# A change to a kernel

A Trainium2 kernel in raw Bass for eight cores. Each change is traced through the code before it is run; then its result is given, and at the end why.

## The reference

~~~python
import jax, jax.numpy as jnp
from jax import lax
import numpy as np
D_MODEL = 1024
BATCH = 16
SEQ = 4096
DEPTH = 1
DEC_BATCH = 16
DEC_SEQ = 16
PAST_LEN = 1024
CHUNK = 64
N_HEADS = 16
N_KV_HEADS = 4
HEAD_DIM = 64
Q_GROUP = N_HEADS // N_KV_HEADS
WINDOW = 128
WINDOW_CHUNKS = WINDOW // CHUNK
ATTN_W = N_HEADS * HEAD_DIM
KV_W = N_KV_HEADS * HEAD_DIM
GMLP_CHUNK = 128
GMLP_GROUPS = 4
GMLP_W = D_MODEL
GMLP_GW = GMLP_W // GMLP_GROUPS
D_FF = ((8 * D_MODEL // 3 + 255) // 256) * 256
IN_W = ATTN_W + 2 * KV_W + 2 * GMLP_W + 2 * D_MODEL
EPS = 1e-6
NEG_INF = -1e30
kernel_name = "chunk_causal_swa_sink_gmlp_hybrid_step"
def rms_norm(x, g):
    xf = x.astype(jnp.float32)
    y = xf * lax.rsqrt(jnp.mean(xf * xf, axis=-1, keepdims=True) + EPS)
    return (y * g.astype(jnp.float32)).astype(x.dtype)
def layer_norm(x, g, b):
    xf = x.astype(jnp.float32)
    mu = jnp.mean(xf, axis=-1, keepdims=True)
    xc = xf - mu
    y = xc * lax.rsqrt(jnp.mean(xc * xc, axis=-1, keepdims=True) + EPS)
    return (y * g.astype(jnp.float32) + b.astype(jnp.float32)).astype(x.dtype)
def sink_attention(q, k, v, sinks, mask):
    s = jnp.einsum('...qhgd,...khd->...hgqk', q, k).astype(jnp.float32) * (HEAD_DIM ** -0.5)
    if mask is not None:
        s = jnp.where(mask, s, NEG_INF)
    sk = sinks.astype(jnp.float32)[:, :, None, None]
    m = jnp.maximum(jnp.max(s, axis=-1, keepdims=True), sk)
    p = jnp.exp(s - m)
    denom = jnp.sum(p, axis=-1, keepdims=True) + jnp.exp(sk - m)
    p = (p / denom).astype(v.dtype)
    return jnp.einsum('...hgqk,...khd->...qhgd', p, v)
def attn_prompt(q, k, v, sinks):
    B, S = q.shape[:2]
    nc = S // CHUNK
    pad = WINDOW_CHUNKS * CHUNK
    qc = q.reshape(B, nc, CHUNK, N_KV_HEADS, Q_GROUP, HEAD_DIM)
    kp = jnp.pad(k, ((0, 0), (pad, 0), (0, 0), (0, 0))).reshape(B, nc + WINDOW_CHUNKS, CHUNK, N_KV_HEADS, HEAD_DIM)
    vp = jnp.pad(v, ((0, 0), (pad, 0), (0, 0), (0, 0))).reshape(B, nc + WINDOW_CHUNKS, CHUNK, N_KV_HEADS, HEAD_DIM)
    kb = jnp.concatenate([kp[:, i:i + nc] for i in range(WINDOW_CHUNKS + 1)], axis=2)
    vb = jnp.concatenate([vp[:, i:i + nc] for i in range(WINDOW_CHUNKS + 1)], axis=2)
    kpos = jnp.arange(nc)[:, None] * CHUNK - pad + jnp.arange((WINDOW_CHUNKS + 1) * CHUNK)[None, :]
    mask = (kpos >= 0)[:, None, None, None, :]
    o = sink_attention(qc, kb, vb, sinks, mask)
    return o.reshape(B, S, ATTN_W)
def attn_sample(q, k, v, cache_k, cache_v, sinks):
    B, T = q.shape[:2]
    kc = jnp.concatenate([cache_k, k], axis=1)
    vc = jnp.concatenate([cache_v, v], axis=1)
    o = sink_attention(q.reshape(B, T, N_KV_HEADS, Q_GROUP, HEAD_DIM), kc, vc, sinks, None)
    w = cache_k.shape[1]
    return o.reshape(B, T, ATTN_W), kc[:, -w:], vc[:, -w:]
def spatial_gate(u, v, w_s, b_s):
    L = v.shape[-3]
    wm = jnp.tril(w_s[:, :L, :L])
    mix = jnp.einsum('gts,...sgc->...tgc', wm, v) + b_s[:, :L].T[:, :, None]
    return u * mix
def trunk_layer(x, n_pre_mix, n_post_mix, n_pre_ffn, n_post_ffn, w_in, sinks, ln_g, ln_b, w_s, b_s,
                w_attn_proj, w_gmlp_proj, w_out, w_ffn_in, w_ffn_out, cache_k, cache_v):
    B, T, _ = x.shape
    h = rms_norm(x, n_pre_mix)
    z = h @ w_in
    offs = np.cumsum([ATTN_W, KV_W, KV_W, 2 * GMLP_W, D_MODEL])
    q, k, v, zg, ga, gb = jnp.split(z, offs, axis=-1)
    k = k.reshape(B, T, N_KV_HEADS, HEAD_DIM)
    v = v.reshape(B, T, N_KV_HEADS, HEAD_DIM)
    if cache_k is None:
        a = attn_prompt(q, k, v, sinks)
        new_k, new_v = k[:, -WINDOW:], v[:, -WINDOW:]
    else:
        a, new_k, new_v = attn_sample(q, k, v, cache_k, cache_v, sinks)
    u, gv = jnp.split(jax.nn.gelu(zg), 2, axis=-1)
    gv = layer_norm(gv, ln_g, ln_b)
    if cache_k is None:
        shp = (B, T // GMLP_CHUNK, GMLP_CHUNK, GMLP_GROUPS, GMLP_GW)
    else:
        shp = (B, T, GMLP_GROUPS, GMLP_GW)
    bm = spatial_gate(u.reshape(shp), gv.reshape(shp), w_s, b_s).reshape(B, T, GMLP_W)
    merged = jax.nn.sigmoid(ga) * (a @ w_attn_proj) + jax.nn.sigmoid(gb) * (bm @ w_gmlp_proj)
    x = x + rms_norm(merged @ w_out, n_post_mix)
    h2 = rms_norm(x, n_pre_ffn)
    g, up = jnp.split(h2 @ w_ffn_in, 2, axis=-1)
    x = x + rms_norm((jax.nn.silu(g) * up) @ w_ffn_out, n_post_ffn)
    return x, new_k, new_v, gv
def setup_inputs(seed: int = 0) -> dict:
    key = jax.random.key(seed)
    ks = jax.random.split(key, 20)
    cache_w = min(WINDOW, PAST_LEN)
    nrm = lambda k, shp, s: jax.random.normal(k, shp, jnp.float32) * s
    return {
        "x_prompt": nrm(ks[0], (BATCH, SEQ, D_MODEL), 1.0),
        "x_sample": nrm(ks[1], (DEC_BATCH, DEC_SEQ, D_MODEL), 1.0),
        "cache_attn_k": nrm(ks[2], (DEPTH, DEC_BATCH, cache_w, N_KV_HEADS, HEAD_DIM), 1.0),
        "cache_attn_v": nrm(ks[3], (DEPTH, DEC_BATCH, cache_w, N_KV_HEADS, HEAD_DIM), 1.0),
        "norm_pre_mix": 1.0 + nrm(ks[4], (DEPTH, D_MODEL), 0.05),
        "norm_post_mix": 1.0 + nrm(ks[5], (DEPTH, D_MODEL), 0.05),
        "norm_pre_ffn": 1.0 + nrm(ks[6], (DEPTH, D_MODEL), 0.05),
        "norm_post_ffn": 1.0 + nrm(ks[7], (DEPTH, D_MODEL), 0.05),
        "w_in": nrm(ks[8], (DEPTH, D_MODEL, IN_W), D_MODEL ** -0.5),
        "attn_sinks": nrm(ks[9], (DEPTH, N_KV_HEADS, Q_GROUP), 1.0),
        "gmlp_ln_g": 1.0 + nrm(ks[10], (DEPTH, GMLP_W), 0.05),
        "gmlp_ln_b": nrm(ks[11], (DEPTH, GMLP_W), 0.02),
        "gmlp_w_s": nrm(ks[12], (DEPTH, GMLP_GROUPS, GMLP_CHUNK, GMLP_CHUNK), GMLP_CHUNK ** -0.5),
        "gmlp_b_s": 1.0 + nrm(ks[13], (DEPTH, GMLP_GROUPS, GMLP_CHUNK), 0.1),
        "w_attn_proj": nrm(ks[14], (DEPTH, ATTN_W, D_MODEL), ATTN_W ** -0.5),
        "w_gmlp_proj": nrm(ks[15], (DEPTH, GMLP_W, D_MODEL), GMLP_W ** -0.5),
        "w_out": nrm(ks[16], (DEPTH, D_MODEL, D_MODEL), D_MODEL ** -0.5),
        "w_ffn_in": nrm(ks[17], (DEPTH, D_MODEL, 2 * D_FF), D_MODEL ** -0.5),
        "w_ffn_out": nrm(ks[18], (DEPTH, D_FF, D_MODEL), D_FF ** -0.5),
    }
def reference(x_prompt, x_sample, cache_attn_k, cache_attn_v, norm_pre_mix, norm_post_mix, norm_pre_ffn,
              norm_post_ffn, w_in, attn_sinks, gmlp_ln_g, gmlp_ln_b, gmlp_w_s, gmlp_b_s, w_attn_proj,
              w_gmlp_proj, w_out, w_ffn_in, w_ffn_out):
    xp, xs = x_prompt, x_sample
    kp_l, vp_l, ks_l, vs_l, gs_l = [], [], [], [], []
    for l in range(DEPTH):
        w = (norm_pre_mix[l], norm_post_mix[l], norm_pre_ffn[l], norm_post_ffn[l], w_in[l], attn_sinks[l],
             gmlp_ln_g[l], gmlp_ln_b[l], gmlp_w_s[l], gmlp_b_s[l], w_attn_proj[l], w_gmlp_proj[l], w_out[l],
             w_ffn_in[l], w_ffn_out[l])
        xp, kp, vp, _ = trunk_layer(xp, *w, None, None)
        xs, ks, vs, gvs = trunk_layer(xs, *w, cache_attn_k[l], cache_attn_v[l])
        kp_l.append(kp); vp_l.append(vp); ks_l.append(ks); vs_l.append(vs); gs_l.append(gvs)
    return (xp, xs, jnp.stack(kp_l), jnp.stack(vp_l), jnp.stack(ks_l), jnp.stack(vs_l), jnp.stack(gs_l))
~~~

## The kernel

This version passes the check below. Parts that the changes do not touch are left out, as marked.

~~~python
import numpy as np
from contextlib import ExitStack
import concourse.bass as bass
import concourse.mybir as mybir
from concourse.bass_utils import run_bass_kernel_spmd
F32 = mybir.dt.float32
BF16 = mybir.dt.bfloat16
AF = mybir.ActivationFunctionType
ALU = mybir.AluOpType
AX = mybir.AxisListType
PE, ACT, DVE, POOL, SP = "pe", "act", "dve", "pool", "sp"
ENGS = [PE, ACT, DVE, POOL, SP]
EIDX = {e: i for i, e in enumerate(ENGS)}
D = 1024
# ... lines 15 to 27 left out
class MK:
# ... lines 29 to 40 left out
    def _deps(self, reads, writes, eng=None):
# ... lines 42 to 60 left out
    def _add(self, eng, emit, reads, writes, dma_sem=None):
# ... lines 62 to 125 left out
    def dma(self, eng, sem, out, in_, reads=(), writes=(), transpose=False):
        def emit(e):
            if transpose:
                return e.dma_start_transpose(out=out, in_=in_)
            return e.dma_start(out=out, in_=in_)
        return self._add(eng, emit, list(reads), list(writes), dma_sem=sem)
    def finish(self):
        nc = self.nc
        with ExitStack() as st:
            esem = {e: st.enter_context(nc.semaphore("s_" + e)) for e in ENGS}
# ... lines 136 to 179 left out
def build_program(n_prompt_tiles=16):
    nc = bass.Bass("TRN2", target_bir_lowering=False)
    dt_in = lambda name, shape: nc.dram_tensor(name, list(shape), F32, kind="ExternalInput").ap()
# ... lines 183 to 185 left out
    ck = dt_in("ck", [2, 128, 256])
    cv = dt_in("cv", [2, 128, 256])
# ... lines 188 to 214 left out
    with ExitStack() as st:
        sb = lambda name, shape, dt: st.enter_context(nc.sbuf_tensor(name, list(shape), dt))
# ... lines 217 to 220 left out
        big = sb("big", [128, 48, 512], BF16)
        C_H, C_U, C_Q, C_ACT, C_GA, C_GB, C_MG = 0, 8, 16, 24, 24, 32, 40
# ... lines 223 to 228 left out
        gvf = sb("gvf", [128, 2, D], F32)
        gvn = sb("gvn", [128, 2, D], BF16)
        y0 = sb("y0", [128, 4, 512], F32)
        PT = y0[:].bitcast(BF16).rearrange("p a (c n) -> p (a c) n", c=2)
        dent = sb("dent", [128, 2, 512], F32)
        junk = sb("junk", [128, D], BF16)
        hst = sb("hst", [128, 2, D], BF16)
        tmpf = sb("tmpf", [128, 4, 512], F32)
        kvo = tmpf[:, 0, :]
        stt = sb("stt", [128, 208], F32)
        gS = sb("gS", [128, 4, D], F32)
        lng = sb("lng", [128, D], F32)
        lnb = sb("lnb", [128, D], F32)
# ... lines 242 to 253 left out
        Vc = sb("Vc", [128, 2, 256], BF16)
        ckb = sb("ckb", [128, 2, 256], BF16)
        banks = [st.enter_context(nc.psum_tensor("ps%d" % i, [128, 512], F32)) for i in range(8)]
        pT_b = 0
        pTv = banks[pT_b][:].bitcast(BF16)
        def BK(t, c0, c1, bl):
            return [(t["bk"], c, b) for c in range(c0, c1) for b in bl]
# ... lines 261 to 281 left out
        def act(out, in_, func, reads, writes, scale=1.0, accum_out=None):
            if accum_out is None:
                m.op(ACT, lambda e: e.activation(out=out, in_=in_, func=func, scale=scale), reads=reads, writes=writes)
            else:
                m.op(ACT, lambda e: e.activation(out=out, in_=in_, func=func, scale=scale, accum_out=accum_out),
                     reads=reads, writes=writes)
        def tcopy(eng, out, in_, reads, writes):
            if eng == ACT:
                m.op(eng, lambda e: e.activation(out=out, in_=in_, func=AF.Copy), reads=reads, writes=writes)
            else:
                m.op(eng, lambda e: e.tensor_copy(out=out, in_=in_), reads=reads, writes=writes)
        def tt(eng, out, in0, in1, op, reads, writes):
            m.op(eng, lambda e: e.tensor_tensor(out=out, in0=in0, in1=in1, op=op), reads=reads, writes=writes)
        def ts(eng, out, in0, s1, s2, op0, op1, reads, writes):
            if s2 is None:
                m.op(eng, lambda e: e.tensor_scalar(out=out, in0=in0, scalar1=s1, scalar2=None, op0=op0),
                     reads=reads, writes=writes)
            else:
                m.op(eng, lambda e: e.tensor_scalar(out=out, in0=in0, scalar1=s1, scalar2=s2, op0=op0, op1=op1),
                     reads=reads, writes=writes)
        def stt_op(eng, out, in0, scalar, in1, op0, op1, reads, writes):
            m.op(eng, lambda e: e.scalar_tensor_tensor(out=out, in0=in0, scalar=scalar, in1=in1, op0=op0, op1=op1),
                 reads=reads, writes=writes)
# ... lines 305 to 330 left out
        def wload(own, key, s):
# ... lines 332 to 336 left out
            if n <= store_use[key]:
                m.dma(POOL, ("ring0", s), slot_v, f32_of[key], writes=[("ring", s)])
                if n == store_use[key]:
                    m.dma(SP, ("cvst", key), b16_of[key], slot_v, reads=[("ring", s)], writes=[key])
            else:
                m.dma(SP, ("ring", s), slot_v, b16_of[key], reads=[key], writes=[("ring", s)])
        def fill_ring():
            while loads and free_slots:
                own, key = loads.pop(0)
                wload(own, key, free_slots.pop(0))
        def getw(own, key):
            s = slot_of[(own, key)]
# ... lines 349 to 357 left out
        def ntmp():
            i = tmp_ctr[0] % 4
            tmp_ctr[0] += 1
            return i
        tms_ctr = [0]
        def wtmp(t):
            if t["sample"]:
                i = tms_ctr[0] % 4
                tms_ctr[0] += 1
                return tmps[:, i, :], ("tmps", i)
            i = ntmp()
            return tmpf[:, i, 0:t["N"]], ("tmpf", i)
# ... lines 370 to 375 stand in the diff
            else:
                act(out_ap, in_ap, AF.Sqrt, rkeys, wkeys)
                m.op(DVE, lambda e: e.reciprocal(out=out_ap, in_=out_ap), reads=wkeys, writes=wkeys)
        plan = []
        now = [0.0]
        def ev(t, fn):
            plan.append((t, len(plan), fn, None))
        def dense(unit, cost):
            plan.append((now[0], len(plan), unit[0], unit[1]))
            now[0] += cost
        def not_before(t):
            now[0] = max(now[0], t)
        UNIT = 1.71
        def xk(s):
            return [("xt", s, 0), ("xt", s, 1)]
        def xload(eng, t, b):
            s = t["xs"][b]
            src = xs[:, :] if t["sample"] else xp[t["seq"], t["t0"] + b * 128:t["t0"] + (b + 1) * 128, :]
            m.dma(eng, ("xld", s, eng), xt[0:t["P"], s, :], src, writes=xk(s))
        def norm_stats(t, b):
            P, s = t["P"], t["xs"][b]
            c = stat(1)
            act(junk[0:P, :], xt[0:P, s, :], AF.Square, xk(s), [("st", c), "junk"], accum_out=stt[0:P, c:c + 1])
            c2 = stat(2)
            ts(DVE, stt[0:P, c2:c2 + 1], stt[0:P, c:c + 1], float(D * EPS), None, ALU.add, None,
               [("st", c)], [("st", c2)])
            rsqrt_op(P, stt[0:P, c2 + 1:c2 + 2], stt[0:P, c2:c2 + 1], [("st", c2)], [("st", c2 + 1)])
            t["r"][b] = c2 + 1
        def norm_scale(t, b, gi):
            P, s, r = t["P"], t["xs"][b], t["r"][b]
            stt_op(DVE, hst[0:P, b % 2, :], xt[0:P, s, :], stt[0:P, r:r + 1], gS[0:P, gi, :], ALU.mult, ALU.mult,
                   xk(s) + [("st", r), ("gS", gi)], [("hst", b % 2)])
        def norm_T(t, b, c0):
            P = t["P"]
            if TQ[0] and not t["sample"] and not (t["last_prompt"] and c0 == C_U):
                m.dma(ACT, ("tr", c0, b), t["big"][:, c0:c0 + 8, b * P:(b + 1) * P], hst[0:P, b % 2, :],
                      reads=[("hst", b % 2)], writes=BK(t, c0, c0 + 8, (b,)), transpose=True)
                return
            for kc in range(8):
                m.op(PE, (lambda kc: lambda e: e.transpose(out=pTv[:, kc * P:(kc + 1) * P],
# ... lines 416 to 423 stand in the diff
                N = t["N"]
                wv, wk = getw(own, key)
                b_ = nb()
                for kc in range(8):
                    mm(b_, banks[b_][:, 0:N], wv[:, kc, c0:c0 + 128], t["big"][:, C_H + kc, 0:N], kc == 0, kc == 7,
                       [wk] + BK(t, C_H + kc, C_H + kc + 1, t["bl"]))
                evict(b_, N)
            return fn, (own, key)
        def ev_act(t, c, func, scale=1.0):
            return lambda b_, N: act(t["big"][:, c, 0:N], banks[b_][:, 0:N], func, [("ps", b_)], BK(t, c, c + 1, t["bl"]),
                                     scale=scale)
        def qkv_units(t):
            P, sample = t["P"], t["sample"]
            out = []
            for c in range(8):
                out.append(ws_unit(t, ("s_win", c // 4), 128 * (c % 4), ev_act(t, C_Q + c, AF.Copy)))
            for j in range(2):
                if sample:
                    f = (lambda j: lambda b_, N: tcopy(DVE, kTs[:, j, :], banks[b_][:, 0:32], [("ps", b_)],
                                                       [("kTs", j)]))(j)
                else:
                    f = (lambda j: lambda b_, N: tcopy(DVE, kT[:, j, 128:640], banks[b_][:, :], [("ps", b_)],
                                                       [("kT", sl, j) for sl in range(1, 5)]))(j)
                out.append(ws_unit(t, ("s_win", 2), 128 * j, f))
            own = t["own"]
            def v_unit(b):
                def fn():
                    wv, wk = getw(own, ("s_win", 2))
                    b_ = nb()
                    need_k = sample or (t["last"] and b == 3)
                    c0 = 0 if need_k else 256
                    for kc in range(8):
                        mm(b_, banks[b_][0:P, c0:512], t["big"][:, C_H + kc, b * P:(b + 1) * P], wv[:, kc, c0:512],
# ... lines 457 to 459 left out
                    if need_k:
# ... lines 461 to 463 left out
                        if sample:
                            for s in range(2):
                                for c, dst in ((0, ks), (256, vs)):
                                    m.dma(YQ[0], kvsem(), dst[s, 112:128, :], tmpf[16 * s:16 * s + 16, ki, c:c + 256],
                                          reads=[("tmpf", ki)])
                        else:
                            for c, dst in ((0, kp), (256, vp)):
                                m.dma(YQ[0], kvsem(), dst[t["seq"], :, :], kvo[:, c:c + 256], reads=[("tmpf", ki)])
                return fn, (own, ("s_win", 2))
            return out + [v_unit(b) for b in range(t["NB"])]
        def attn_S(t, n, b, tp, which):
            PP = (n % 2) * 4
            sample = t["sample"]
# ... lines 477 to 479 left out
            if sample:
                s_ = b
# ... lines 482 to 515 left out
        BO, BD = 3, 4
        def attn_PV(t, n, b, tp):
            PP = (n % 2) * 4
            sample = t["sample"]
            W = 64 if sample else 512
            NQ = 16 if sample else 128
            if sample:
                for half in range(2):
                    hs0 = half * 64
                    pp = PP + half * 2
                    vc0 = 128 * tp + 64 * half
                    P1 = PT[:, pp, 0:64]
                    P2 = PT[0:32, pp + 1, 0:64]
                    oo = banks[BO][hs0:hs0 + 64, 0:W]
                    od = banks[BD][hs0:hs0 + 64, 0:W]
                    mm(BO, oo, Vc[:, b, vc0:vc0 + 64], P1, True, False, [("Vc", b), ("PT", pp)])
                    mm(BO, oo, Vts[:, vc0:vc0 + 64], P2, False, True, ["Vts", ("PT", pp + 1)])
                    mm(BD, od, ones[:, 0:64], P1, True, False, ["ones", ("PT", pp)])
                    mm(BD, od, ones[0:32, 0:64], P2, False, True, ["ones", ("PT", pp + 1)])
            else:
                first = t["first"] and b == 0
                for bank_i in (BD, BO):
                    for which in ((1, 2) if not first else (2,)):
                        for half in range(2):
                            hs0 = half * 64
                            pp = PP + half * 2 + (which - 1)
                            vc0 = 128 * tp + 64 * half
                            slot = b if which == 1 else b + 1
                            lhs = Vt[:, slot, vc0:vc0 + 64] if bank_i == BO else ones[:, 0:64]
                            rk = [("Vt", slot), ("PT", pp)] if bank_i == BO else ["ones", ("PT", pp)]
                            mm(bank_i, banks[bank_i][hs0:hs0 + 64, :], lhs, PT[:, pp, :], which == 1 or first,
                               which == 2, rk)
            d_i = n % 2
            dv = dent[:, d_i, 0:W]
            esb = es2[:, 4 * tp:4 * tp + 4].unsqueeze(2).to_broadcast([128, 4, NQ])
# ... lines 551 to 556 stand in the diff
            m.op(DVE, lambda e: e.reciprocal(out=dv, in_=dv), reads=[("dent", n % 2, h)], writes=[("dent", n % 2, h)])
        def attn_fin(t, n, b, tp):
            sample = t["sample"]
            W = 64 if sample else 512
# ... lines 561 to 566 stand in the diff
               BK(t, C_Q + 4 * tp, C_Q + 4 * tp + 4, (0 if sample else b,)))
        def attn_cache(s):
            for j in range(2):
                m.op(PE, (lambda j: lambda e: e.transpose(out=pTv[:, j * 128:(j + 1) * 128],
                                                          in_=ckb[:, s, j * 128:(j + 1) * 128],
                                                          identity=ident[:]))(j),
                     reads=[("ckb", s), "ident"], writes=[("ps", pT_b)])
            tcopy(DVE, kTc[:, s, :, :], pTv[:, 0:256].rearrange("p (j t) -> p j t", j=2), [("ps", pT_b)],
                  [("kTc", s)])
        def plan_attn(t, t0, span, more=None):
            pairs = [(t, b, tp) for b in range(4) for tp in range(2)]
            if more is not None:
                extra = [(more, b, tp) for b in range(2) for tp in range(2)]
                pairs = [p for k in range(4) for p in (pairs[2 * k], pairs[2 * k + 1], extra[k])]
            cost = [0.35 if p[0]["sample"] else 1.0 for p in pairs] + [1.0]
            unit = span / sum(cost)
            a = t0
            for n in range(len(pairs) + 1):
                W = unit * cost[n]
                if n < len(pairs):
                    u, b, tp = pairs[n]
                    ev(a, (lambda u, n, b, tp: lambda: attn_S(u, n, b, tp, 1))(u, n, b, tp))
                    ev(a + 0.5 * W, (lambda u, n, b, tp: lambda: attn_S(u, n, b, tp, 2))(u, n, b, tp))
                if n > 0:
                    u, b, tp = pairs[n - 1]
                    k = n - 1
                    ev(a + 0.1 * W, (lambda u, n, b, tp: lambda: attn_PV(u, n, b, tp))(u, k, b, tp))
                    ev(a + 0.3 * W, (lambda u, n: lambda: attn_recip(u, n, 0))(u, k))
                    ev(a + 0.5 * W + 0.01, (lambda u, n: lambda: attn_recip(u, n, 1))(u, k))
                    ev(a + 0.75 * W, (lambda u, n, b, tp: lambda: attn_fin(u, n, b, tp))(u, k, b, tp))
                a += W
            end = t0 + span
            if not t["last_prompt"]:
                def carry():
                    tcopy(PX[0], kT[:, :, 0:128], kT[:, :, 512:640], [("kT", 4, 0), ("kT", 4, 1)],
                          [("kT", 0, 0), ("kT", 0, 1)])
                    tcopy(PX[0], Vt[:, 0, :], Vt[:, 4, :], [("Vt", 4)], [("Vt", 0)])
                ev(end, carry)
            return end
        def u_units(t):
            return [ws_unit(t, ("s_win", 3 + f // 4), 128 * (f % 4), ev_act(t, C_U + f, AF.Gelu_apprx_tanh))
                    for f in range(8)]
        def gv_unit(t, b, hh):
            own = t["own"]
            def fn():
                P = t["P"]
                wv, wk = getw(own, ("s_win", 5 + hh))
                b_ = nb()
                for kc in range(8):
                    mm(b_, banks[b_][0:P, :], t["big"][:, C_H + kc, b * P:(b + 1) * P], wv[:, kc, :], kc == 0, kc == 7,
                       [wk] + BK(t, C_H + kc, C_H + kc + 1, (b,)))
# ... lines 618 to 623 stand in the diff
            t["ln"][b] = c
            for hh in range(2):
                m.op(DVE, (lambda hh: lambda e: e.bn_stats(out=stt[0:P, c + 6 * hh:c + 6 * hh + 6],
                                                           in_=gvf[0:P, g, hh * 512:(hh + 1) * 512]))(hh),
                     reads=[("gvf", g, hh)], writes=[("st", c + 6 * hh)])
            m.op(DVE, lambda e: e.bn_aggr(out=stt[0:P, c + 12:c + 14], in_=stt[0:P, c:c + 12]),
                 reads=[("st", c), ("st", c + 6)], writes=[("st", c + 12)])
            ts(DVE, stt[0:P, c + 14:c + 15], stt[0:P, c + 13:c + 14], float(EPS), None, ALU.add, None,
               [("st", c + 12)], [("st", c + 14)])
            rsqrt_op(P, stt[0:P, c + 15:c + 16], stt[0:P, c + 14:c + 15], [("st", c + 14)], [("st", c + 15)])
        def ln_b_step(t, b):
            P, g, c = t["P"], b % 2, t["ln"][b]
            for hh in range(2):
                cs = slice(hh * 512, (hh + 1) * 512)
# ... lines 638 to 651 stand in the diff
            b_ = nb()
# ... lines 653 to 660 stand in the diff
                else:
                    mm(b_, o, lhs, WmT[:, j // 2, :], True, True, rk + ["WmT"])
            uk = BK(t, C_U + j0, C_U + j0 + nj, (b,))
            uv = t["big"][:, C_U + j0:C_U + j0 + nj, b * P:(b + 1) * P]
            pv = banks[b_][:, 0:nj * P]
            if sample:
                tt(DVE, uv, pv.rearrange("p (j t) -> p j t", j=nj), uv, ALU.mult, [("ps", b_)] + uk, uk)
                return
            ti = ntmp()
            tt(DVE, tmpf[:, ti, :].rearrange("p (g k t) -> p g k t", g=2, k=2),
# ... lines 671 to 677 stand in the diff
            ev(t0 + 2.0, lambda: ln_b_step(t, b))
            ev(sp, lambda: spatial(t, b, 0))
            if not t["sample"]:
                ev(sp + 1.5, lambda: spatial(t, b, 1))
            return sp + 1.6
        def gate_units(t):
            out = []
            for n in range(16):
                c = C_GA + n if n < 8 else C_GB + n - 8
                out.append(ws_unit(t, ("s_win", 7 + n // 4), 128 * (n % 4), ev_act(t, c, AF.Tanh, 0.5)))
            return out
        def merge_unit(t, f, second):
            own = t["own"]
            key = ("s_wgp" if second else "s_wap", f // 4)
            def fn():
                N = t["N"]
                j = f % 4
                wv, wk = getw(own, key)
                b_ = nb()
                c0 = C_U if second else C_Q
                for kc in range(8):
                    mm(b_, banks[b_][:, 0:N], wv[:, kc, j * 128:(j + 1) * 128], t["big"][:, c0 + kc, 0:N], kc == 0, kc == 7,
                       [wk] + BK(t, c0 + kc, c0 + kc + 1, t["bl"]))
                v1, k1 = wtmp(t)
                c = (C_GB if second else C_GA) + f
                stt_op(DVE, v1, t["big"][:, c, 0:N], 1.0, banks[b_][:, 0:N], ALU.add, ALU.mult,
                       [("ps", b_)] + BK(t, c, c + 1, t["bl"]), [k1])
                if not second:
                    t["m1"] = (v1, k1)
                else:
                    v0, k0 = t["m1"]
                    tt(PX[0], t["big"][:, C_MG + f, 0:N], v0, v1, ALU.add, [k0, k1],
                       BK(t, C_MG + f, C_MG + f + 1, t["bl"]))
            return fn, (own, key)
        def wout_unit(t, b, n):
            own = t["own"]
# ... lines 714 to 738 left out
        def pn_b(t, b):
            P, s, r = t["P"], t["xs"][b], t["r"][b]
            for n in range(2):
                b_ = t["wb"][(b, n)]
                t1 = ntmp()
                cs = slice(n * 512, (n + 1) * 512)
# ... lines 745 to 749 left out
        def ffn_units(t, i, jj):
            own = t["own"]
# ... lines 752 to 779 left out
        def fo_part(t, n, c, b):
            k0, k1 = FCH[c]
            own = t["own"]
# ... lines 783 to 805 left out
        def fo_fin(t, b, nx):
            P, s, r = t["P"], t["xs"][b], t["r"][b]
            yv, yk = y0_of(t, b)
            dst = ys[:, :] if t["sample"] else yp[t["seq"], t["t0"] + b * 128:t["t0"] + (b + 1) * 128, :]
            for n in range(2):
                cs = slice(n * 512, (n + 1) * 512)
                t1 = ntmp()
                if n == 0:
                    src, sk = yv, yk
                else:
                    src, sk = banks[t["wb"][b]][0:P, :], [("ps", t["wb"][b])]
                stt_op(DVE, tmpf[0:P, t1, :], src, stt[0:P, r:r + 1], gS[0:P, 3, cs], ALU.mult, ALU.mult,
                       sk + [("st", r), ("gS", 3)], [("tmpf", t1)])
                tt(PX[0] if n == 0 else DVE, tmpf[0:P, t1, :], xt[0:P, s, cs], tmpf[0:P, t1, :], ALU.add,
                   [("tmpf", t1), ("xt", s, n)], [("tmpf", t1)])
                m.dma(YQ[0], ("yst", t1, YQ[0]), dst[:, cs], tmpf[0:P, t1, :], reads=[("tmpf", t1)])
            held.discard(t["wb"][b])
            if nx is not None:
                zero_corners(2 * b, DVE)
                zero_corners(2 * b + 1, DVE)
                if nx["xs"]:
                    xload(YQ[0], nx, b)
        def zero_corners(pp, eng):
            Pv = PT[:, pp, :].rearrange("p (g q) -> p g q", g=4)
            ap = Pv[0:64, :, 64:128] if pp % 2 == 0 else Pv[64:128, :, 0:64]
            memset(eng, ap, 0.0, [("PT", pp)])
        tiles = []
        for i in range(n_prompt_tiles):
            t0 = (i % 8) * 512
            tiles.append(dict(sample=False, seq=i // 8, t0=t0, P=128, NB=4, N=512, bl=ALLB, first=t0 == 0,
                              last=t0 + 512 == SEQ, last_prompt=i == n_prompt_tiles - 1, big=big, bk="B",
                              xs=[(i % 2) * 4 + b for b in range(4)]))
        NT = len(tiles)
# ... lines 839 to 845 stand in the diff
            xload(SP, tiles[0], b)
        m.dma(SP, ("c_g", 0), gS[:, 0, :], g_in[0][0:1, :].partition_broadcast(128), writes=[("gS", 0)])
        xload(SP, smp, 0)
        memset(POOL, negh[:], -0.5, ["negh"])
        memset(POOL, ones[:], 1.0, ["ones"])
        memset(POOL, tri[:], 1.0, ["tri"])
        m.op(POOL, lambda e: e.affine_select(out=tri[:], in_=tri[:], pattern=[[-1, 128]],
                                             compare_op=ALU.is_equal, fill=0.0, base=0, channel_multiplier=1),
             reads=["tri"], writes=["tri"])
        tcopy(DVE, ident[:], tri[:], ["tri"], ["ident"])
        memset(POOL, msk[:], 1.0, ["msk"])
        m.op(POOL, lambda e: e.affine_select(out=msk[:, 0, :], in_=msk[:, 0, :], pattern=[[0, 64]],
                                             compare_op=ALU.is_ge, fill=0.0, base=15, channel_multiplier=-1),
             reads=["msk"], writes=["msk"])
        m.op(POOL, lambda e: e.affine_select(out=msk[:, 1, :], in_=msk[:, 1, :], pattern=[[0, 64]],
                                             compare_op=ALU.is_ge, fill=0.0, base=-16, channel_multiplier=1),
             reads=["msk"], writes=["msk"])
        memset(POOL, tri[:], 1.0, ["tri"])
        m.op(POOL, lambda e: e.affine_select(out=tri[:], in_=tri[:], pattern=[[1, 128]],
# ... lines 865 to 875 stand in the diff
        def consts_a():
            memset(DVE, w16, 0.0, [("gvf", 0, 1)])
            m.fence([SP], BK(tiles[0], C_H, C_H + 8, (3,)))
            m.dma(SP, "c_es", es[:], sinks[0:1, :].partition_broadcast(128), writes=["es"])
            m.dma(SP, "c_ws", wst, w_s[:, :, :], writes=[("gvf", 0, 0)])
            for s in range(2):
                m.dma(SP, ("c_w16", s), w16[16 * s:16 * s + 16, :, 16 * s:16 * s + 16], w_s[0:16, :, 0:16],
                      reads=[("gvf", 0, 1)], writes=[("w16", s)])
            m.dma(SP, "c_bs", bsB[:].rearrange("p g t -> p (g t)"), b_s[0:1, :].partition_broadcast(128), writes=["bsB"])
            m.dma(SP, "c_b16", b16, b_s16[0:1, :], writes=[("tmpf", 3)])
            m.dma(SP, "c_lng", lng[:], ln_g[0:1, :].partition_broadcast(128), writes=["lng"])
            m.dma(SP, "c_lnb", lnb[:], ln_b[0:1, :].partition_broadcast(128), writes=["lnb"])
        def consts_use():
            act(es[:], es[:], AF.Exp, ["es"], ["es"])
            tt(DVE, WmT[:], wst, tri[:].unsqueeze(1).to_broadcast([128, 4, 128]), ALU.mult,
               [("gvf", 0, 0), "tri"], ["WmT"])
            tt(DVE, WmT16[:], w16, tri[0:32, 0:32].unsqueeze(1).to_broadcast([32, 4, 32]), ALU.mult,
               [("gvf", 0, 1), ("w16", 0), ("w16", 1), "tri"], ["WmT16"])
            tcopy(DVE, bs16[0:1, :, :], b16.rearrange("p (g t) -> p g t", g=4), [("tmpf", 3)], ["bs16"])
            for tp_ in range(2):
                for hf in range(2):
                    tcopy(DVE, es2[64 * hf:64 * hf + 64, 4 * tp_:4 * tp_ + 4],
                          es[64 * hf:64 * hf + 64, 4 * (2 * tp_ + hf):4 * (2 * tp_ + hf) + 4], ["es"], ["es2"])
        def consts_b():
            m.fence([SP], BK(tiles[0], C_GA, C_GA + 8, ALLB))
            for i in range(1, 4):
                m.dma(SP, ("c_g", i), gS[:, i, :], g_in[i][0:1, :].partition_broadcast(128), writes=[("gS", i)])
            for b in range(4):
                xload(SP, tiles[1], b)
            for s in range(2):
                for src_c, dst_c in ((ck, ks), (cv, vs)):
                    m.dma(SP, kvsem(), dst_c[s, 0:112, :], src_c[s, 16:128, :])
        def consts_b_use():
            for i in range(1, 4):
                act(gS[:, i, :], gS[:, i, :], AF.Copy, [("gS", i)], [("gS", i)], scale=32.0)
        def plan_norm(t, gi, c0, t0, gap):
            e = t0
            for b in range(t["NB"]):
                a = t0 + gap * b
                ev(a, (lambda b: lambda: norm_stats(t, b))(b))
                ev(a + 2.5, (lambda b: lambda: norm_scale(t, b, gi))(b))
                ev(a + 4.6, (lambda b: lambda: norm_T(t, b, c0))(b))
                e = a + 4.7
            return e
        P1B = (1, 2, 3, 4, 5, 6, 7)
# ... lines 921 to 926 stand in the diff
        not_before(e_n)
        def both(tu, su, n):
            for k in range(n):
                if k < len(tu):
                    dense(tu[k], UNIT)
                if k < len(su):
                    dense(su[k], SC)
        both(qkv_units(t)[0:10], qkv_units(smp)[0:10], 10)
        both(qkv_units(t)[10:], qkv_units(smp)[10:], 4)
        ev(now[0], lambda: set_banks(P3B))
        ev(now[0] - 3 * UNIT, consts_use)
        for s_ in range(2):
            ev(now[0] + 4 + s_, (lambda s_: lambda: attn_cache(s_))(s_))
        ev(now[0], lambda: PX.__setitem__(0, POOL))
        s0 = now[0]
# ... lines 942 to 963 stand in the diff
            nn = tiles[i + 2] if i + 2 < NT else nowhere if nx else None
            fin = nx is None
            ev(now[0], lambda: set_banks(P1B))
            e_n1 = plan_norm(nx, 0, C_H, now[0] + 0.5, 6.0) if nx else 0.0
            for f in range(8):
                for second in (False, True):
                    dense(merge_unit(t, f, second), UNIT)
            def plan_post(t, b, a):
                ev(a, lambda: pn_a(t, b))
                ev(a + 2.3, lambda: pn_b(t, b))
                ev(a + 5.0, lambda: norm_stats(t, b))
                ev(a + 7.5, lambda: norm_scale(t, b, 2))
                ev(a + 9.8, lambda: norm_T(t, b, C_U))
                return a + 9.9
            e_n3 = now[0]
            for b in range(4):
                for n in range(2):
                    dense(wout_unit(t, b, n), UNIT)
                e_n3 = plan_post(t, b, now[0])
            if fin:
                smp["own"] = i
                for f in range(8):
                    for second in (False, True):
                        dense(merge_unit(smp, f, second), SC)
                for n in range(2):
                    dense(wout_unit(smp, 0, n), UNIT)
                plan_post(smp, 0, now[0])
            if nx:
                not_before(e_n1)
                for k, f in enumerate(qkv_units(nx)):
                    dense(f, UNIT if k < 10 else UNIT / 2)
            not_before(e_n3)
            ev(now[0], lambda: set_banks(P3B))
            s0 = now[0]
# ... lines 998 to 1014 left out
            e_sp = now[0]
            def put_gv(k):
                e = e_sp
                for _ in range(k):
                    if gvs:
                        b, hh = gvs.pop(0)
# ... lines 1021 to 1024 left out
            e_sp = put_gv(4)
# ... lines 1026 to 1038 left out
            else:
                for c in range(3):
                    for b in range(4):
                        fo_part(t, 0, c, b)
                    if c < 2:
                        e_sp = put_gv(2)
# ... lines 1045 to 1081 left out
def make_in_maps(inputs):
# ... lines 1083 to 1085 left out
    ck = f(inputs["cache_attn_k"])[0].reshape(16, 128, 256)
    cv = f(inputs["cache_attn_v"])[0].reshape(16, 128, 256)
# ... lines 1088 to 1142 left out
~~~

## The check

Each version is built for the chip and then run in the instruction-level simulator with its race detector on. The run must end, and the outputs must be finite and agree with the reference within bounds. A version can fail by a data race, a semaphore race, a deadlock, NaN or inf, wrong values, a read of memory that it has not written, or a refusal by the build. The simulator fills memory that was never written with NaN and refuses most reads of bytes that still belong to an earlier tile.

## Change 1, to the kernel above

~~~diff
--- before.py
+++ after.py
@@ -370,6 +370,7 @@
         PX = [DVE]
         YQ = [ACT]
         TQ = [False]
+        PRO = [True]
         def rsqrt_op(P, out_ap, in_ap, rkeys, wkeys):
             if PX[0] == POOL:
                 tt(POOL, out_ap, in_ap, negh[0:P, 0:1], ALU.pow, rkeys + ["negh"], wkeys)
@@ -416,8 +417,8 @@
                                                            in_=hst[0:P, b % 2, kc * 128:(kc + 1) * 128],
                                                            identity=ident[0:P, 0:P]))(kc),
                      reads=[("hst", b % 2), "ident"], writes=[("ps", pT_b)])
-            act(t["big"][:, c0:c0 + 8, b * P:(b + 1) * P], pTv[:, 0:8 * P].rearrange("p (k t) -> p k t", k=8), AF.Copy,
-                [("ps", pT_b)], BK(t, c0, c0 + 8, (b,)))
+            tcopy(DVE if PRO[0] and b % 2 else ACT, t["big"][:, c0:c0 + 8, b * P:(b + 1) * P],
+                  pTv[:, 0:8 * P].rearrange("p (k t) -> p k t", k=8), [("ps", pT_b)], BK(t, c0, c0 + 8, (b,)))
         def ws_unit(t, key, c0, evict):
             own = t["own"]
             def fn():
@@ -551,6 +552,10 @@
             tt(DVE, dv.rearrange("p (g q) -> p g q", g=4),
                banks[BD][:, 0:W].rearrange("p (g q) -> p g q", g=4), esb, ALU.add,
                [("ps", BD), "es2"], [("dent", d_i, 0), ("dent", d_i, 1)])
+            if PRO[0] and not sample:
+                ti = ntmp()
+                t["ao"][n] = ti
+                tcopy(ACT, tmpf[:, ti, :], banks[BO][:, :], [("ps", BO)], [("tmpf", ti)])
         def attn_recip(t, n, h):
             W = 32 if t["sample"] else 256
             dv = dent[:, n % 2, h * W:(h + 1) * W]
@@ -561,6 +566,13 @@
             NQ = 16 if sample else 128
             dv = dent[:, n % 2, 0:W]
             a_out = t["big"][:, C_Q + 4 * tp:C_Q + 4 * tp + 4, b * NQ:(b + 1) * NQ]
+            if n in t["ao"]:
+                ti = t["ao"][n]
+                tt(POOL, a_out, tmpf[:, ti, :].rearrange("p (g q) -> p g q", g=4),
+                   dv.rearrange("p (g q) -> p g q", g=4), ALU.mult,
+                   [("tmpf", ti), ("dent", n % 2, 0), ("dent", n % 2, 1)],
+                   BK(t, C_Q + 4 * tp, C_Q + 4 * tp + 4, (b,)))
+                return
             tt(DVE, a_out, banks[BO][:, 0:W].rearrange("p (g q) -> p g q", g=4),
                dv.rearrange("p (g q) -> p g q", g=4), ALU.mult,
                [("ps", BO), ("dent", n % 2, 0), ("dent", n % 2, 1)],
@@ -618,6 +630,13 @@
                 act(gvf[0:P, b % 2, hh * 512:(hh + 1) * 512], banks[b_][0:P, :], AF.Gelu_apprx_tanh, [("ps", b_)],
                     [("gvf", b % 2, hh)])
             return fn, (own, ("s_win", 5 + hh))
+        def gn_of(t, b):
+            g = b % 2
+            if t["sample"]:
+                return junk[:, :], ["junk", "junk"]
+            if t["own"] == 0 and b >= 2:
+                return hst[:, g, :], [("hst", g)] * 2
+            return gvn[:, g, :], [("gvn", g, 0), ("gvn", g, 1)]
         def ln_a(t, b):
             P, g = t["P"], b % 2
             c = stat(16)
@@ -638,14 +657,13 @@
                 gk = [("gvf", g, hh)]
                 stt_op(DVE, gvf[0:P, g, cs], gvf[0:P, g, cs], stt[0:P, c + 12:c + 13], lng[0:P, cs], ALU.subtract,
                        ALU.mult, gk + [("st", c + 12), "lng"], gk)
-                dst, dk = (gvf, gk) if t["sample"] else (gvn, [("gvn", g, hh)])
-                stt_op(DVE, dst[0:P, g, cs], gvf[0:P, g, cs], stt[0:P, c + 15:c + 16], lnb[0:P, cs], ALU.mult,
+                nv, nk = gn_of(t, b)
+                dst, dk = (gvf[0:P, g, cs], gk) if t["sample"] else (nv[0:P, cs], [nk[hh]])
+                stt_op(DVE, dst, gvf[0:P, g, cs], stt[0:P, c + 15:c + 16], lnb[0:P, cs], ALU.mult,
                        ALU.add, gk + [("st", c + 15), "lnb"], dk)
             if t["sample"]:
                 m.dma(YQ[0], "st_gs", gs[:, :], gvf[0:P, g, :], reads=[("gvf", g, 0), ("gvf", g, 1)])
-                for hh in range(2):
-                    cs = slice(hh * 512, (hh + 1) * 512)
-                    tcopy(DVE, gvn[0:P, g, cs], gvf[0:P, g, cs], [("gvf", g, hh)], [("gvn", g, hh)])
+                tcopy(DVE, nv[0:P, :], gvf[0:P, g, :], [("gvf", g, 0), ("gvf", g, 1)], [nk[0]])
         def spatial(t, b, half):
             P, g, sample = t["P"], b % 2, t["sample"]
             jr = range(8) if sample else range(4 * half, 4 * half + 4)
@@ -653,8 +671,9 @@
             nj, j0 = len(jr), jr[0]
             for jj, j in enumerate(jr):
                 o = banks[b_][:, jj * P:(jj + 1) * P]
-                lhs = gvn[0:P, g, j * 128:(j + 1) * 128]
-                rk = [("gvn", g, j // 4)]
+                nv, nk = gn_of(t, b)
+                lhs = nv[0:P, j * 128:(j + 1) * 128]
+                rk = [nk[j // 4]]
                 if sample:
                     mm(b_, o, lhs, WmT16[0:P, j // 2, :], True, False, rk + ["WmT16"])
                     mm(b_, o, ones[0:1, 0:128], bs16[0:1, j // 2, :], False, True, ["ones", "bs16"])
@@ -671,7 +690,8 @@
                pv.rearrange("p (g k t) -> p g k t", g=2, k=2),
                bsB[:, 2 * half:2 * half + 2, :].unsqueeze(2).to_broadcast([128, 2, 2, 128]), ALU.add,
                [("ps", b_), "bsB"], [("tmpf", ti)])
-            tt(PX[0], uv, tmpf[:, ti, :].rearrange("p (j t) -> p j t", j=nj), uv, ALU.mult, [("tmpf", ti)] + uk, uk)
+            px = DVE if PRO[0] and b % 2 else PX[0]
+            tt(px, uv, tmpf[:, ti, :].rearrange("p (j t) -> p j t", j=nj), uv, ALU.mult, [("tmpf", ti)] + uk, uk)
         def plan_ln(t, b, t0, sp=0.0):
             sp = max(sp, t0 + 6.0)
             ev(t0, lambda: ln_a(t, b))
@@ -839,7 +859,7 @@
         smp = dict(sample=True, P=32, NB=1, N=32, bl=(0,), xs=[4], first=False, last=False, big=bigs, bk="BS", last_prompt=False)
         for i, t in enumerate(tiles + [smp]):
             t["own"] = i % NT
-            for k in ("r", "ln", "wb", "sq", "fb"):
+            for k in ("r", "ln", "wb", "sq", "fb", "ao"):
                 t[k] = {}
         nowhere = dict(xs=None)
         for b in range(4):
@@ -865,11 +885,11 @@
                                              compare_op=ALU.is_ge, fill=0.0, base=0, channel_multiplier=-1),
              reads=["tri"], writes=["tri"])
         memset(DVE, PT[:], 0.0, [("PT", i) for i in range(8)])
-        act(gS[:, 0, :], gS[:, 0, :], AF.Copy, [("gS", 0)], [("gS", 0)], scale=32.0)
         m.fence([POOL], [k for b in range(4) for k in xk(b)])
-        for s_ in range(2):
-            m.dma(POOL, ("c_ck", s_), ckb[:, s_, :], ck[s_, :, :], writes=[("ckb", s_)])
-            m.dma(POOL, ("c_cv", s_), Vc[:, s_, :], cv[s_, :, :], writes=[("Vc", s_)])
+        def load_cache():
+            for s_ in range(2):
+                m.dma(POOL, ("c_ck", s_), ckb[:, s_, :], ck[s_, :, :], writes=[("ckb", s_)])
+                m.dma(POOL, ("c_cv", s_), Vc[:, s_, :], cv[s_, :, :], writes=[("Vc", s_)])
         wst = gvf[:, 0, 0:512].rearrange("p (g t) -> p g t", g=4)
         w16 = gvf[0:32, 0, 512:640].rearrange("p (g t) -> p g t", g=4)
         b16 = tmpf[0:1, 3, 0:128]
@@ -921,6 +941,8 @@
         P3B = (5, 6, 7)
         SC = 0.45
         t = tiles[0]
+        ev(0.0, load_cache)
+        ev(2.2, lambda: ts(DVE, gS[:, 0, :], gS[:, 0, :], 32.0, None, ALU.mult, None, [("gS", 0)], [("gS", 0)]))
         e_n = plan_norm(t, 0, C_H, 0.0, 1.5)
         e_n = max(e_n, plan_norm(smp, 0, C_H, 6.0, 1.5))
         ev(e_n, consts_a)
@@ -942,22 +964,30 @@
         both(gate_units(t)[0:8], gate_units(smp)[0:8], 8)
         ev(now[0], consts_b)
         both(gate_units(t)[8:], gate_units(smp)[8:], 8)
-        e_at = plan_attn(t, s0 + 0.1, 46.0, smp)
-        u_end = now[0] + 12 * UNIT + 8 * SC
-        for b in range(2):
-            for hh in range(2):
-                dense(gv_unit(t, b, hh), UNIT)
-            plan_ln(t, b, now[0], u_end + 0.1 + 2.0 * b)
-        both(u_units(t), u_units(smp), 8)
-        for b in range(2, 4):
-            for hh in range(2):
-                dense(gv_unit(t, b, hh), UNIT)
-            plan_ln(t, b, now[0])
-        for hh in range(2):
-            dense(gv_unit(smp, 0, hh), UNIT)
-        e_sp = plan_ln(smp, 0, now[0] + 2.0)
+        e_at = plan_attn(t, s0 + 0.1, now[0] - s0, smp)
+        uu, us = u_units(t), u_units(smp)
+        for k in range(2):
+            for b in (2 * k, 2 * k + 1):
+                for hh in range(2):
+                    dense(gv_unit(t, b, hh), UNIT)
+                ev(now[0] + 0.1, (lambda b: lambda: ln_a(t, b))(b))
+                ev(now[0] + 2.1, (lambda b: lambda: ln_b_step(t, b))(b))
+            if k:
+                for hh in range(2):
+                    dense(gv_unit(smp, 0, hh), UNIT)
+                ev(now[0] + 0.1, lambda: ln_a(smp, 0))
+                ev(now[0] + 2.1, lambda: ln_b_step(smp, 0))
+            both(uu[4 * k:4 * k + 4], us[4 * k:4 * k + 4], 4)
+            for b in range(2 * k + 2):
+                if k == 0 or b >= 2:
+                    ev(now[0] + 0.1 + 0.2 * b, (lambda b: lambda: spatial(t, b, 0))(b))
+                if k == 1:
+                    ev(now[0] + 1.1 + 0.2 * b, (lambda b: lambda: spatial(t, b, 1))(b))
+        ev(now[0] + 2.0, lambda: spatial(smp, 0, 0))
+        e_sp = now[0] + 2.1
         ev(now[0], consts_b_use)
         not_before(max(e_at, e_sp) + 0.1)
+        ev(now[0], lambda: PRO.__setitem__(0, False))
         for i in range(NT):
             t = tiles[i]
             nx = tiles[i + 1] if i + 1 < NT else None
~~~

### Trace

1. Hunks, in order.
- `PRO = [True]` is a new flag.
- `norm_T` evicts bank 0 on DVE for odd `b` while `PRO` holds.
- `attn_PV` adds an ACT copy from bank 3 (`BO`) to `tmpf[:, ti, :]`.
- `attn_fin` gets a POOL multiply on that copy.
- `gn_of` picks `junk`, `hst` or `gvn`. `ln_b_step` and `spatial` use it.
- `spatial` picks DVE or POOL through `px`.
- Every tile dict gets `"ao"`.
- The cache DMAs move into `load_cache`, and the `gS` 0 scaling moves to DVE at 2.2.
- The prologue schedule is rewritten: attention span, gv/u order, and `spatial` split by halves.
- `PRO` is cleared before the main loop.

2. `norm_T`. DVE reads `pTv`, a bf16 view of bank 0, and writes SBUF bf16. The PSUM page lets VectorE read any dtype there. The next transposes into bank 0 carry `writes=[("ps", pT_b)]` and the copy carries that key as a read, so the order is declared. Closed.

3. `attn_PV` and `attn_fin`. `ti = ntmp()` takes one of four `tmpf` slots at PV(n), and fin(n) reads it later in the same step (0.1W, then 0.75W). Could four other `ntmp()` calls fall between them? The span is `now[0] - s0` = 16 × (1.71 + 0.45) = 34.56. The costs add to 8 + 4·0.35 + 1 = 10.4, so one unit is 3.32. Gate units do not call `ntmp`, and the gv phase starts only at `now[0]`, after the last fin. So one slot is live at a time.
- DVE reads bank 4 and ACT reads bank 3, which are different banks.
- The POOL multiply has `a_out`, `tmpf` and `dent` as operands, all SBUF, so the GpSimd ban on PSUM is kept.
- `t["ao"]` is filled under the event's own tile `u`, a parameter. For `smp` it stays empty.

4. `attn_cache` timing under the shorter span. The caches are transposed at s0+4 and s0+5. The first sample pair is index 2, starting at s0 + 0.1 + 2·3.32 ≈ s0 + 6.7. The order holds.

5. `load_cache` and the `gS` scaling. `load_cache` is the first event at 0.0. The writes to `("ckb", s_)` and `("Vc", s_)` keep their keys, and their readers come much later. The f32 to bf16 cast stays on the POOL queue, where the DMA page requires a cast to be. The `gS` scaling at 2.2 precedes the first `norm_scale` at 2.5 and carries key `("gS", 0)`. Closed.

6. `gn_of` and the lifetime of the normalized values. Half 1 of blocks 0 and 1 now runs only after trip k=1, because `spatial(t, b, 1)` is emitted under `if k == 1`. So `gvn[:, 0]` and `gvn[:, 1]`, holding blocks 0 and 1, must survive the `ln_b_step` of blocks 2 and 3. The guard for that is `if t["own"] == 0 and b >= 2: return hst[...]`. The sample's copy goes to `junk`, whose other printed writer is `norm_stats`. The next tile's norm starts after `not_before(max(e_at, e_sp) + 0.1)`. The buffers are therefore right, provided `t` is tile 0 when these functions run.

7. Which `t` runs? `ev` does `plan.append((t, len(plan), fn, None))`, so it stores the function and does not call it. The new lines include
`ev(now[0] + 0.1, (lambda b: lambda: ln_a(t, b))(b))`,
`ev(now[0] + 2.1, (lambda b: lambda: ln_b_step(t, b))(b))` and
`ev(now[0] + 0.1 + 0.2 * b, (lambda b: lambda: spatial(t, b, 0))(b))`.
Only `b` is bound; `t` is a free variable of `build_program`. The removed code went through `plan_ln(t, b, ...)`, where `t` is a parameter. The other tile-dependent events printed pass through such a parameter (`plan_norm`, `plan_post`), bind `u` explicitly, as `plan_attn` does, or name `smp` or a fixed tile directly.

8. Is `t` rebound before the events run? Right after the prologue comes `for i in range(NT): t = tiles[i]`, in the same scope. The code that runs the plan is among the left-out lines. The printed lines show no run of the plan between the prologue and the loop, and events are stored with times: `plan_post` events of one tile run past dense units placed after them. A sort and run after the loop is what this structure implies. Then `t` is `tiles[15]`, whose `own` is `i % NT` = 15.

9. Following that by hand.
- `gv_unit(t, b, hh)` was called directly at planning time, so it holds tile 0 and writes `gvf[:, b % 2]` correctly.
- `ln_a(tiles[15], b)` stores `t["ln"][b]` in tile 15's dict, and `ln_b_step(tiles[15], b)` finds it there. P is 128 either way, so the statistics and the normalization come out right.
- Trip k=0: b=0 goes to `gvn[:, 0]` and b=1 to `gvn[:, 1]`. `spatial(·, 0, 0)` and `spatial(·, 1, 0)` read them. `big` and `bk="B"` are shared by all prompt tiles, so u chunks 0–3 get the right product.
- Trip k=1: b=2 calls `gn_of` with `own` = 15, so the `hst` branch is not taken and `gvn[:, 0]` is overwritten. b=3 overwrites `gvn[:, 1]`.
- After the last u units: `spatial(·, 0, 1)` reads `gvn[:, 0]` for j = 4..7. It holds block 2's normalized values, where block 0's are needed. `spatial(·, 1, 1)` reads block 3's. Blocks 2 and 3 themselves read their own values and come out right.

10. Does this show as a race? The overwrite carries keys `("gvn", g, hh)`, and the matmuls read the same keys in emission order, so each access is ordered. The bytes are written and finite. The fault is silent: 256 tokens of the first tile get a wrong mix in channels 512–1023, which goes through `w_gmlp_proj` into `merged` and `yp`. The normalized values there are uncorrelated with the right ones, so the error is of the order of that half of the gmlp branch.

11. Other places.
- Gv slot 0 for the sample: its gv units start at T+6.84, after `ln_b_step` of b=2 at T+5.52 (T is the start of trip 1). Clean.
- Sample events name `smp` directly and are not rebound before it matters: `gn_of` tests `t["sample"]` first.
- Weight use is now 5, 6, 3, 5, 6, 4. The ring allocation lines are left out; no printed line objects.
- Half 0 runs for b 0,1 at k=0 and for b 2,3 at k=1; half 1 runs for all four at k=1. Each (b, half) occurs once.
- `px` sends odd blocks to DVE, with SBUF operands only.

12. Weighing. The late-bound `t` is met on every schedule once the plan is run after the loop. It breaks the `own == 0` test that keeps blocks 0 and 1 of `gvn` alive. Two lesser ways out remain: an unseen run loop that reuses the name `t` would stop the build in Python, and a plan flushed early would hide the fault. The forecast is finite wrong values in the first prompt tile.

Verdict before the run: it gives wrong values (chance of passing: 14 in 100).

### Result

The version gave wrong values.

~~~text
output 0 (16, 4096, 1024): relative error 7.860e-02 (under 2e-2 is asked for); farthest at (8, 242, 246): -1.7977876663208008 for 3.9469830989837646
output 1 (16, 16, 1024): relative error 4.767e-03 (under 2e-2 is asked for); farthest at (14, 12, 741): -2.1159415245056152 for -2.0733845233917236
output 2 (1, 16, 128, 4, 64): relative error 2.343e-03 (under 2e-2 is asked for); farthest at (0, 6, 44, 0, 19): 0.23188966512680054 for 0.24340829253196716
output 3 (1, 16, 128, 4, 64): relative error 2.351e-03 (under 2e-2 is asked for); farthest at (0, 11, 76, 3, 27): -1.6291111707687378 for -1.6400331258773804
output 4 (1, 16, 128, 4, 64): relative error 8.329e-04 (under 2e-2 is asked for); farthest at (0, 13, 121, 0, 22): 0.3806751072406769 for 0.37124359607696533
output 5 (1, 16, 128, 4, 64): relative error 8.296e-04 (under 2e-2 is asked for); farthest at (0, 15, 116, 2, 44): -0.26133882999420166 for -0.24858258664608002
output 6 (1, 16, 16, 1024): relative error 2.699e-03 (under 2e-2 is asked for); farthest at (0, 15, 4, 784): 1.3667311668395996 for 1.3855552673339844
~~~

## Trying a fix

Steps 7 to 9 found this: the late-bound `t` skips the `hst` branch, so `gvn` loses blocks 0 and 1 before half 1. The farthest point, (8, 242, 246), is token 242, in block 1 of a first tile. All four prologue event lines need `t` bound when planned.

~~~diff
--- before.py
+++ after.py
@@ -971,6 +971,6 @@
                 for hh in range(2):
                     dense(gv_unit(t, b, hh), UNIT)
-                ev(now[0] + 0.1, (lambda b: lambda: ln_a(t, b))(b))
-                ev(now[0] + 2.1, (lambda b: lambda: ln_b_step(t, b))(b))
+                ev(now[0] + 0.1, (lambda t, b: lambda: ln_a(t, b))(t, b))
+                ev(now[0] + 2.1, (lambda t, b: lambda: ln_b_step(t, b))(t, b))
             if k:
                 for hh in range(2):
@@ -981,7 +981,7 @@
             for b in range(2 * k + 2):
                 if k == 0 or b >= 2:
-                    ev(now[0] + 0.1 + 0.2 * b, (lambda b: lambda: spatial(t, b, 0))(b))
+                    ev(now[0] + 0.1 + 0.2 * b, (lambda t, b: lambda: spatial(t, b, 0))(t, b))
                 if k == 1:
-                    ev(now[0] + 1.1 + 0.2 * b, (lambda b: lambda: spatial(t, b, 1))(b))
+                    ev(now[0] + 1.1 + 0.2 * b, (lambda t, b: lambda: spatial(t, b, 1))(t, b))
         ev(now[0] + 2.0, lambda: spatial(smp, 0, 0))
         e_sp = now[0] + 2.1
~~~

With tile 0 bound, blocks 2 and 3 go to `hst[:, 0]` and `hst[:, 1]`, and `gvn` keeps blocks 0 and 1 until their second halves. The `hst` path runs for the first time. Its writes and matmul reads carry `("hst", g)`, the prologue norms are over by then, and the next tile's norm is planned after the last `spatial`. Both buffers are bf16 with the same shape, so no space is added. A hidden second fault is the small remaining risk. Chance of passing: 93 in 100.

The patched version passed the check.

The pass confirms that the four closures reached the wrong tile: with `t` passed in at planning time, the outputs agree with the reference, and no second fault shows in the simulator. The patched version was not run on a chip. This cures the fault and gives up nothing of the change; the schedule, the half split and the `hst` buffer all stay. The hunks were tested together, so none is proven alone.

## Why change 1 failed

The deciding rule is the code's own late binding. `ev` only stores a function, and a free `t` in it is looked up when the function is called. Before the change `plan_ln` took `t` as a parameter. The old kernel also reused `gvn`, but half 1 of block 1 was planned at u_end + 3.6, before block 2's `ln_b_step` at u_end + 5.42. The emitted program computes the wrong product, so a chip would return wrong values too.

The trace in hindsight. Step 9 decided it, building on steps 7 and 8. Recounted: 16 × 2.16 = 34.56; 8 + 1.4 + 1 = 10.4; a unit of 3.32; T+5.52 before T+6.84. These figures hold.

Step 8 rested on left-out lines (where the plan is run), and so did the ring remark in step 11. The failing result and the repair together settle what mattered in the first: `t` was no longer tile 0 when the events ran. That it was then `tiles[15]` stays an inference. They also end the two ways out named in step 12. The patched version supports the ring order and the `tmpf` copy, in the simulator only.

To carry over. When a change moves deferred calls out of a helper that took the tile as a parameter into closures in a scope that rebinds that name, check every free variable against its value when the plan runs, especially where buffer choice depends on it.
